# A change to a kernel

A Trainium2 kernel in raw Bass. Each change is traced through the code before it is run; then its result is given, and at the end why.

## The inputs

From the reference program:

~~~python
D_MODEL = 1024
BATCH = 1
SEQ = 256
DEPTH = 2
DEC_BATCH = 8
DEC_SEQ = 8
PAST_LEN = 2048
PAGE_SIZE = 128
D_MIX = D_MODEL
D_SSD = D_MIX // 2
SSD_HEAD_DIM = 64
N_SSD_HEADS = D_SSD // SSD_HEAD_DIM
N_SSD_GROUPS = 2
SSD_HEADS_PER_GROUP = N_SSD_HEADS // N_SSD_GROUPS
D_STATE = 128
CONV_W = 4
CONV_DIM = D_SSD + 2 * N_SSD_GROUPS * D_STATE
D_ATTN = D_MIX - D_SSD
HEAD_DIM = 64
N_Q_HEADS = D_ATTN // HEAD_DIM
N_KV_HEADS = 2
Q_PER_KV = N_Q_HEADS // N_KV_HEADS
KV_DIM = N_KV_HEADS * HEAD_DIM
WINDOW = 128
BLOCK = 128
ROPE_THETA = 10000.0
N_META = 16
META_PAD = (-N_META) % BLOCK
IN_DIM = D_SSD + CONV_DIM + N_SSD_HEADS + D_ATTN + 2 * KV_DIM
D_FF = 2816
N_EXPERTS = 8
TOP_K = 2
MOE_BLOCK = 128
N_DENSE = (DEPTH + 1) // 2
N_MOE = DEPTH // 2
EPS = 1e-6
NEG = -1e30
ATTN_SCALE = HEAD_DIM ** -0.5
kernel_name = 'hymba_ssd_swa_sink_moe_step'
~~~

The reference program's inputs, by name, type and shape:

~~~text
x_prompt: float32 [1, 256, 1024]
x_sample: float32 [8, 8, 1024]
state_ssm: float32 [2, 8, 8, 64, 128]
state_conv: float32 [2, 8, 3, 1024]
cache_meta_k: float32 [2, 8, 16, 2, 64]
cache_meta_v: float32 [2, 8, 16, 2, 64]
cache_win_k: float32 [2, 8, 128, 2, 64]
cache_win_v: float32 [2, 8, 128, 2, 64]
meta_tokens: float32 [16, 1024]
norm_mix_w: float32 [2, 1024]
w_in: float32 [2, 1024, 2312]
conv_w: float32 [2, 4, 1024]
conv_b: float32 [2, 1024]
dt_bias: float32 [2, 8]
a_log: float32 [2, 8]
d_skip: float32 [2, 8]
ssd_norm_w: float32 [2, 512]
q_norm_w: float32 [2, 64]
k_norm_w: float32 [2, 64]
sinks: float32 [2, 8]
attn_norm_w: float32 [2, 512]
w_out: float32 [2, 1024, 1024]
norm_ffn_w: float32 [2, 1024]
w_gate: float32 [1, 1024, 2816]
w_up: float32 [1, 1024, 2816]
w_down: float32 [1, 2816, 1024]
w_router: float32 [1, 1024, 8]
moe_w_gate: float32 [1, 8, 1024, 2816]
moe_w_up: float32 [1, 8, 1024, 2816]
moe_w_down: float32 [1, 8, 2816, 1024]
~~~

## The kernel

This version passes the check below. Parts that the changes do not touch are left out, as marked.

~~~python
from contextlib import ExitStack
import numpy as np
import concourse.bass as bass
from concourse import mybir
F32 = mybir.dt.float32
U32 = mybir.dt.uint32
I32 = mybir.dt.int32
ALU = mybir.AluOpType
ACT = mybir.ActivationFunctionType
AX = mybir.AxisListType
D = 1024
DK = D // 128
LAYERS = 2
META, SEQ = 16, 256
NP = META + SEQ
SB, ST = 8, 8
NT = NP + SB * ST
TILES = ((0, 128), (128, 128), (256, NT - 256))
HEADS, STATE, CONV_W = 8, 128, 4
NPAD = NP + 3 + SB * (ST + 3)
RAWC = NP + (SB + 1) * (ST + 3)
NCONV = NPAD - 3
S0 = NP + 3
WIN = 128
FF = 2816
FC = FF // 128
EXPERTS = 8
SLOTS = 112
ROUTED = NT - META
PASSES = 3
ROWS_OF_RANK = (108, 112, 100, 96, 90, 86, 82, 78)
RANK_AT = (0, 7, 1, 6, 2, 5, 4, 3)
ROWS_AT = tuple(ROWS_OF_RANK[r] for r in RANK_AT)
FIRST_KEY = 4096.0
EPS = 1e-6
NEG = -1e30
# ... lines 37 to 42 stand in the diff
IN_SLABS, OUT_SLABS = 10, 4
FOLDED = (0, 6, 3, 6)
SAMPLE_COLS = ((0, 80, 208), (192, 0, 128))
UPPER = ((0, NT), (128, NT), (256, NT))
UOFF = (0, NT, NT + NT - 128)
UCOLS = NT + (NT - 128) + (NT - 256)
PAIRS = ((0, NP), (128, NP - 128), (256, NT - 256))
POFF = (0, NP, 2 * NP - 128)
PCOLS = 2 * NP - 128 + NT - 256
LOWER = (128, 256, NT)
LOFF = (0, 128, 384)
LCOLS = 128 + 256 + NT
PARAM_ROWS = 64
R_MIX, R_FFN, R_CW, R_CB, R_SSD, R_ATT = 0, 8, 16, 48, 56, 60
def constants():
    t = np.arange(NT)
    seq = np.where(t < NP, 0, 1 + (t - NP) // ST)
    same = seq[:, None] == seq[None, :]
    upper = (same & (t[:, None] <= t[None, :])).astype(np.float32)
    lower = (same & (t[:, None] > t[None, :])).astype(np.float32)
    def rows(a):
        return np.pad(a, ((0, 128 - a.shape[0]), (0, 0)))
    parts = {"ident": np.eye(128, dtype=np.float32)}
    parts["upper"] = np.concatenate([rows(upper[a:a + n, UPPER[i][0]:]) for i, (a, n) in enumerate(TILES)], 1)
    parts["lower"] = np.concatenate([rows(lower[a:a + n, :LOWER[i]]) for i, (a, n) in enumerate(TILES)], 1)
    parts["halves"] = np.kron(np.eye(2), np.ones((64, 64))).astype(np.float32)
    turn = np.zeros((128, 128), np.float32)
    for m in range(128):
        if m % 64 < 32:
            turn[m + 32, m] = -1.0
        else:
            turn[m - 32, m] = 1.0
    parts["turn"] = turn
    pos = np.where(t < NP, t, PAST + (t - NP) % ST).astype(np.float32)
    inv = np.float32(10000.0) ** (-np.arange(32, dtype=np.float32) / np.float32(32))
    ang = (pos[None, :] * inv[np.arange(128) % 32][:, None]).astype(np.float32).astype(np.float64)
    parts["cos"] = np.cos(ang).astype(np.float32)
    parts["sin"] = np.sin(ang).astype(np.float32)
    def mask(ok):
        return rows(np.where(ok, 0.0, NEG).astype(np.float32))
    def prompt(i0, ni, nj):
        i, j = np.arange(i0, i0 + ni)[:, None], np.arange(nj)[None, :]
        return mask((j <= i) & ((j < META) | (i - j < WIN)))
    parts["mask0"] = prompt(0, 128, 128)
    parts["mask1"] = prompt(128, 128, 256)
# ... lines 88 to 97 left out
    parts["expert"] = (np.arange(128)[:, None] % 32 == np.arange(EXPERTS)[None, :]).astype(np.float32)
# ... lines 99 to 116 left out
GROUP = 4
# ... lines 118 to 123 left out
def weight_loads(a, l):
    whole = slice(0, 128)
# ... lines 126 to 128 left out
    rows = w.rearrange("(k p) n -> p k n", p=128)
# ... lines 130 to 132 left out
    for part in range(2):
        slabs.append([(whole, lambda s: s.rearrange("p (k n) -> p k n", k=4), w[512 * part:512 * part + 512, 1544:2056].rearrange("(k p) n -> p k n", p=128))])
# ... lines 135 to 137 left out
    for i in range(2):
        slabs.append([(slice(64 * g, 64 * g + 64), lambda s: s.rearrange("p (k n) -> p k n", k=4),
# ... lines 140 to 159 left out
def hymba_step(nc, a, o):
    fixed = weight_loads(a, 0) + weight_loads(a, 1)
    seen = [0] * RING
    arrives = []
    for n, loads in enumerate(fixed):
        seen[n % RING] += 16 * len(loads)
        arrives.append(seen[n % RING])
    fixed_seen = list(seen)
    FIRST = (0, IN_SLABS + OUT_SLABS + FFN_SLABS)
    MOE0 = len(fixed)
    scope = ExitStack()
    with scope:
# ... lines 172 to 177 left out
        ring = sb("ring", RING * SLAB)
# ... lines 179 to 188 left out
        xg_rows = nc.dram_tensor("xg_rows", [(PASSES * EXPERTS + 1) * SLOTS, D], F32, kind="Internal").ap()
        y_rows = nc.dram_tensor("y_rows", [(PASSES * EXPERTS + 1) * SLOTS, D], F32, kind="Internal").ap()
        crowded = sb("crowded", 1 + EXPERTS, I32)
        order_of = sb("order_of", EXPERTS, U32)
# ... lines 193 to 202 left out
        slots = [ring[:, i * SLAB:(i + 1) * SLAB] for i in range(RING)]
# ... lines 204 to 283 left out
        yT = arena[:, 10864:10864 + DK * SLOTS]
        pick = arena[:, 10864:10864 + 3 * SLOTS].rearrange("p (i s) -> p i s", i=3)
        last_pick = arena[:, 11300:11300 + 3 * SLOTS].rearrange("p (i s) -> p i s", i=3)
        last_rows = arena[0:SLOTS, 8608:8608 + NT]
        xrows = arena[0:SLOTS, 13300:13300 + D]
        blank = arena[0:SLOTS, 10440:10440 + D]
        ysum = arena[:, 14400:14400 + 6 * D].rearrange("p (i c n) -> p i c n", i=3, c=2)
        gsil = [arena[:, 11760 + GROUP * SLOTS * i:11760 + GROUP * SLOTS * (i + 1)] for i in range(2)]
        route = arena[:, 12700:13100]
        w_row = arena[:, 14400:14400 + D]
        ranks = arena[:, 13120:13248]
        logitsT = arena[:, 13300:13300 + NT]
        rstd_t = arena[:, 13110:13113]
        def R(i, n=24, w=8):
            return route[:, i:i + n].rearrange("p (i e) -> p i e", e=w)
        sm = [0]
        def little(n):
            sm[0] += n
            assert sm[0] <= 512
            return small[:, sm[0] - n:sm[0]]
        eps = little(1)
        qkw = [little(1) for _ in range(4)]
        dskip = [little(4) for _ in range(LAYERS)]
        sinks = [little(8) for _ in range(LAYERS)]
        sink_s = [little(2) for _ in range(LAYERS)]
        dtb = [little(8) for _ in range(LAYERS)]
        alog = [little(8) for _ in range(LAYERS)]
        nega = little(8)
        dt = little(24).rearrange("p (i h) -> p i h", i=3)
        dta = little(24).rearrange("p (i h) -> p i h", i=3)
        dw = [little(24) for _ in range(5)]
        cstok = little(24).rearrange("p (i h) -> p i h", i=3)
        wdec = little(24).rearrange("p (i h) -> p i h", i=3)
        sink_c = [little(2) for _ in range(LAYERS)]
        nsink = [little(18) for _ in range(LAYERS)]
        nsink_s = [little(2) for _ in range(LAYERS)]
        nm, es, sums = little(18), little(18), little(18)
        nm_s, es_s, sums_s = little(2), little(2), little(2)
        rstd_y = little(2)
        csrow = rstd[0:8, :]
        ones = sb("ones", 128)
        slab_here = [sem(f"slab_here{i}") for i in range(RING)]
        slab_free = sem("slab_free")
        ident_here, const_here, tokens_here, params_here, small_here, sinks_here = (
            sem(x) for x in ("ident_here", "const_here", "tokens_here", "params_here", "small_here", "sinks_here"))
        conv_rows_here, caches_here, router_here = sem("conv_rows_here"), [sem(f"caches_here{i}") for i in range(2)], sem("router_here")
        h0_here = [sem(f"h0_here{i}") for i in range(4)]
        states_stored, kv_stored, outputs_stored = [sem(f"states_stored{i}") for i in range(2)], sem("kv_stored"), sem("outputs_stored")
        set_up, params_psum = sem("set_up"), sem("params_psum")
        xin_psum, xT_ready = sem("xin_psum"), sem("xT_ready")
        squares_ready, squares_added, sum_psum, rstd_ready, hn_ready = (sem(x) for x in ("squares_ready", "squares_added", "sum_psum", "rstd_ready", "hn_ready"))
        prev_psum, prev_ready = sem("prev_psum"), sem("prev_ready")
        proj_psum, proj_dve, proj_raw, proj_z = sem("proj_psum"), sem("proj_dve"), sem("proj_raw"), sem("proj_z")
        qksq_ready, qksum_psum, qkrstd_ready, qkn_ready, rot_psum, qk_ready = (
            sem(x) for x in ("qksq_ready", "qksum_psum", "qkrstd_ready", "qkn_ready", "rot_psum", "qk_ready"))
        conv_ready, xbc_ready, tail_psum, tail_ready = (sem(x) for x in ("conv_ready", "xbc_ready", "tail_psum", "tail_ready"))
        dt_dve, dt_act, cs_psum, cs_ready, wdec_ready = (
            sem(x) for x in ("dt_dve", "dt_act", "cs_psum", "cs_ready", "wdec_ready"))
        tok_psum, tok_ready, keys_psum, keys_ready = (sem(x) for x in ("tok_psum", "tok_ready", "keys_psum", "keys_ready"))
        tail_cols_ready, qs_ready = sem("tail_cols_ready"), sem("qs_ready")
        score_psum, negmax_ready, exp_ready, probT_psum, probT_even, probT_odd, att_psum = (
            sem(x) for x in ("score_psum", "negmax_ready", "exp_ready", "probT_psum", "probT_even", "probT_odd", "att_psum"))
        c_score_psum, c_negmax_ready, c_exp_ready, c_probT_psum, c_probT_ready, c_few_ready, c_att_psum = (
            sem(x) for x in ("c_score_psum", "c_negmax_ready", "c_exp_ready", "c_probT_psum", "c_probT_ready", "c_few_ready", "c_att_psum"))
        es_ready, ytile_ready, ysq_ready, yscaled, yturn_psum, att_mixed = (
            sem(x) for x in ("es_ready", "ytile_ready", "ysq_ready", "yscaled", "yturn_psum", "att_mixed"))
        s_KT_psum, s_KT_ready, s_score_psum, s_negmax_ready, s_exp_ready, s_prob_ready = (
            sem(x) for x in ("s_KT_psum", "s_KT_ready", "s_score_psum", "s_negmax_ready", "s_exp_ready", "s_prob_ready"))
        s_probT_psum, s_probT_dve, s_probT_act, s_att_psum = (
            sem(x) for x in ("s_probT_psum", "s_probT_dve", "s_probT_act", "s_att_psum"))
        cb_psum, cb_ready, sums_kept, decay_rows_here, decay_exp, M_ready, ypair_psum, y_ready, Bexp_ready = (
            sem(x) for x in ("cb_psum", "cb_ready", "sums_kept", "decay_rows_here", "decay_exp", "M_ready", "ypair_psum", "y_ready", "Bexp_ready"))
        h0T_psum, h0T_act, h0T_dve, xw_ready, pstate_ready, sstate_psum, sstate_ready, half_psum, half_added = (
            sem(x) for x in ("h0T_psum", "h0T_act", "h0T_dve", "xw_ready", "pstate_ready", "sstate_psum", "sstate_ready", "half_psum", "half_added"))
        mixsq_ready, mixsum_psum, mixrstd_ready, mix_ready, out_psum = (
            sem(x) for x in ("mixsq_ready", "mixsum_psum", "mixrstd_ready", "mix_ready", "out_psum"))
        gu_psum, silu_ready, hid_ready, down_psum = sem("gu_psum"), sem("silu_ready"), sem("hid_ready"), sem("down_psum")
        logit_psum, chosen, gates_exp, count_psum, placed = (sem(x) for x in ("logit_psum", "chosen", "gates_exp", "count_psum", "placed"))
        router_ready, raw_psum, raw_kept, xtok_act = (sem(x) for x in ("router_ready", "raw_psum", "raw_kept", "xtok_act"))
        xg_psum, xg_ready = sem("xg_psum"), sem("xg_ready")
        rows_blank, rows_scattered, xrows_here = (sem(x) for x in ("rows_blank", "rows_scattered", "xrows_here"))
        yT_psum, yT_ready, y_psum, ytok_ready, ytok_free, y_stored = (sem(x) for x in ("yT_psum", "yT_ready", "y_psum", "ytok_ready", "ytok_free", "y_stored"))
        y_here = [sem(f"y_here{i}") for i in range(3)]
        xtok_psum, summed, tokens_stored = (sem(x) for x in ("xtok_psum", "summed", "tokens_stored"))
        last_picked, last_psum, last_ready, last_added = (sem(x) for x in ("last_picked", "last_psum", "last_ready", "last_added"))
        dve_step, act_step = sem("dve_step"), sem("act_step")
        def sstate_bank(pr, q):
            return 3 if q and pr < 3 else 0
        block = scope.enter_context(nc.Block())
        first_pass = 0
        def slab(n):
            return slots[n % RING]
        def wait_slab(pe, n):
            pe.wait_ge(slab_here[n % RING], arrives[n])
        @block.sync
        def _(sp):
            xp, xs, mt = a["x_prompt"][0], a["x_sample"].rearrange("b t d -> (b t) d"), a["meta_tokens"]
            sp.dma_start(xtok_in[0:META, 0, :], mt).then_inc(tokens_here, 16)
            sp.dma_start(xtok_in[META:128, 0, :], xp[0:112, :]).then_inc(tokens_here, 16)
            sp.dma_start(xtok_in[:, 1, :], xp[112:240, :]).then_inc(tokens_here, 16)
            sp.dma_start(xtok_in[0:16, 2, :], xp[240:256, :]).then_inc(tokens_here, 16)
            sp.dma_start(xtok_in[16:80, 2, :], xs).then_inc(tokens_here, 16)
            for n, loads in enumerate(fixed):
                if n == 4:
                    sp.dma_start(const[:, 128:], a["const"][:, 128:]).then_inc(const_here, 16)
                if n >= RING:
                    sp.wait_ge(slab_free, n - RING + 1)
                for rows, view, src in loads:
                    sp.dma_start(view(slab(n)[rows, :]), src).then_inc(slab_here[n % RING], 16)
            def expert_rows(k, where):
# ... lines 394 to 400 stand in the diff
                    s = (MOE0 + j) % RING
                    sp.wait_ge(slab_free, k * FFN_SLABS + (MOE0 + j - RING + 1))
                    if j < GU_SLABS:
                        which, k0, nk, c0, cols = gu_slab(j)
                        w = (a["moe_w_gate"], a["moe_w_up"])[which]
                        dst = slots[s].rearrange("p (k n) -> p k n", k=nk)
                        src = w[0, e, 128 * k0:128 * (k0 + nk), c0:c0 + cols].rearrange("(k p) n -> p k n", p=128)
                    else:
                        r0 = 256 * (j - GU_SLABS)
                        dst = slots[s].rearrange("p (r n) -> p r n", r=2)
                        src = a["moe_w_down"][0, e, r0:r0 + 256, :].rearrange("(r p) n -> p r n", p=128)
                    n = dst.shape[1]
                    for i in range(PARTS):
                        if n >= PARTS:
# ... lines 415 to 420 stand in the diff
                    sp.wait_ge(placed, 3)
# ... lines 422 to 428 stand in the diff
                sp.wait_ge(summed, done + 1)
                sp.dma_start(yp[0:112, :], x_tok[META:128, 0, :]).then_inc(tokens_stored, 16)
                sp.wait_ge(summed, done + 2)
                sp.dma_start(yp[112:240, :], x_tok[:, 1, :]).then_inc(tokens_stored, 16)
                sp.wait_ge(summed, done + 3)
                sp.dma_start(yp[240:256, :], x_tok[0:16, 2, :]).then_inc(tokens_stored, 16)
                sp.dma_start(ys, x_tok[16:80, 2, :]).then_inc(tokens_stored, 16)
            outputs(0)
            sp.wait_ge(tokens_stored, 16 * 4)
            with sp.If(fullest > 0):
                expert_rows(EXPERTS - 1, EXPERTS)
                with sp.Fori(1, PASSES) as b:
                    with sp.Fori(0, EXPERTS) as e:
                        expert_slabs(b * EXPERTS + e, e, b * EXPERTS + e + 1)
                outputs(3)
                sp.wait_ge(tokens_stored, 16 * 8)
        @block.gpsimd
        def _(pool):
            pool.memset(ones[:, :], 1.0).then_inc(set_up, 1)
            pool.memset(small[:, :], 0.0).then_inc(set_up, 1)
            pool.wait_ge(set_up, 2)
            pool.memset(eps, EPS).then_inc(set_up, 1)
            with nc.allow_non_contiguous_dma(reason="small tables"):
                def fold_squares(n):
                    sq = squares[n]
                    for k in range(1, FOLDED[n] + 1):
                        pool.wait_ge(squares_ready, DK * n + k + 1)
                        if k > 1:
                            pool.wait_ge(squares_added, sum(FOLDED[:n]) + k - 1)
                        nc.gpsimd.tensor_tensor(sq[:, 0, :], sq[:, 0, :], sq[:, k, :], ALU.add).then_inc(squares_added, 1)
                def sample_caches(l, half):
                    bs = slice(4 * half, 4 * half + 4)
                    pool.dma_start(winK[half], a["cache_win_k"][l, bs].rearrange("b w g d -> w b (g d)")).then_inc(caches_here[half], 16)
                    pool.dma_start(winV[half], a["cache_win_v"][l, bs].rearrange("b w g d -> w b (g d)")).then_inc(caches_here[half], 16)
                def meta_caches(l):
                    pool.dma_start(metK[:, :], a["cache_meta_k"][l].rearrange("b w g d -> (b w) (g d)")).then_inc(caches_here[0], 16)
                    pool.dma_start(metV[:, :, :], a["cache_meta_v"][l].rearrange("(h b) w g d -> (b w) h (g d)", h=2)).then_inc(caches_here[0], 16)
                def load_conv_rows(l):
                    pool.dma_start(conv_rows[0:24, :], a["state_conv"][l].rearrange("b r n -> (b r) n")).then_inc(conv_rows_here, 16)
                def load_tables(l):
                    for g in range(2):
                        half = slice(64 * g, 64 * g + 64)
                        pool.dma_start(qkw[2 * l][half, :], a["k_norm_w"][l].rearrange("(d o) -> d o", o=1)).then_inc(small_here, 16)
                        pool.dma_start(qkw[2 * l + 1][half, :], a["q_norm_w"][l].rearrange("(d o) -> d o", o=1)).then_inc(small_here, 16)
                        pool.dma_start(dskip[l][half, :], a["d_skip"][l][g:8:2].partition_broadcast(64)).then_inc(small_here, 16)
                    pool.dma_start(sinks[l], a["sinks"][l].partition_broadcast(128)).then_inc(small_here, 16)
                    pool.dma_start(dtb[l], a["dt_bias"][l].partition_broadcast(128)).then_inc(small_here, 16)
                    pool.dma_start(alog[l], a["a_log"][l].partition_broadcast(128)).then_inc(small_here, 16)
                load_conv_rows(0)
                pool.wait_ge(set_up, 3)
                pool.wait_ge(xin_psum, 4)
                load_tables(0)
                pool.wait_ge(proj_psum, 1)
                for l in range(LAYERS):
                    if l:
                        pool.wait_ge(hid_ready, 1)
                        load_conv_rows(l)
                        pool.wait_ge(small_here, 16 * 9 * l)
                        load_tables(l)
                        pool.memset(blank[:, :], 0.0).then_inc(set_up, 1)
                        pool.wait_ge(set_up, 4)
                        pool.dma_start(xg_rows.rearrange("(s r) d -> s r d", s=SLOTS), bc(blank, 1, PASSES * EXPERTS + 1)).then_inc(rows_blank, 16)
                        pool.dma_start(y_rows.rearrange("(s r) d -> s r d", s=SLOTS), bc(blank, 1, PASSES * EXPERTS + 1)).then_inc(rows_blank, 16)
# ... lines 492 to 495 left out
                    for kind, src, dst in (("k", a["cache_win_k"], o["s_win_k"]), ("v", a["cache_win_v"], o["s_win_v"])):
                        pool.dma_start(dst[l, :, 0:WIN - ST].rearrange("b w g d -> b w (g d)"),
                                       src[l, :, ST:WIN].rearrange("b w g d -> b w (g d)")).then_inc(outputs_stored, 16)
# ... lines 499 to 531 left out
                    if l:
# ... lines 533 to 537 left out
                        nc.gpsimd.tensor_tensor(router[:, :, 0:EXPERTS], wdt, bc(params[:, r0:r0 + DK], 2, EXPERTS), ALU.mult).then_inc(router_ready, 1)
# ... lines 539 to 564 left out
                def rows_back(rows, paced=False):
                    for i, (t0, n) in enumerate(TILES):
                        for c in range(2):
                            if paced:
                                pool.wait_ge(gu_psum, 2 * FC + 2 * GROUPS * (EXPERTS - 1) + 7 + 2 * i + c)
# ... lines 570 to 572 left out
                for k in range(EXPERTS - 1):
                    expert_rows(k, RANK_AT[k], k)
# ... lines 575 to 577 left out
                with pool.If(fullest > 0):
                    with pool.Fori(1, PASSES) as b:
                        with pool.Fori(0, EXPERTS) as e:
                            expert_rows(b * EXPERTS + e, b * EXPERTS + e, b * EXPERTS + e - 1)
# ... lines 582 to 590 left out
        def _(pe):
            mm = nc.tensor.matmul
            owed = [0]
            def pay(ins):
                if owed[0]:
                    ins.then_inc(slab_free, 1)
                    owed[0] -= 1
                return ins
# ... lines 599 to 604 left out
            def norm_sums(n):
                first = FOLDED[n]
                if first:
                    pe.wait_ge(squares_added, sum(FOLDED[:n + 1]))
                for k in (0, *range(first + 1, DK)):
                    pe.wait_ge(squares_ready, DK * n + k + 1)
                    i = mm(bank[0][:, 0:NT], ones[:, :], squares[n][:, k, :], start=(k == 0), stop=(k == DK - 1))
                    if k < DK - 1:
                        pay(i)
                i.then_inc(sum_psum, 1)
            pe.wait_ge(ident_here, 16)
            pe.wait_ge(set_up, 3)
            pe.wait_ge(tokens_here, 80)
# ... lines 618 to 625 left out
            for l in range(LAYERS):
# ... lines 627 to 634 left out
                def column_chunk(out, w, c0):
                    for k in range(DK):
                        ins = mm(out, w[:, k, c0:c0 + 128], hnT[:, k, :], start=(k == 0), stop=(k == DK - 1))
                        if k < DK - 1:
                            pay(ins)
# ... lines 640 to 654 left out
                for c in range(4):
                    if c >= 2:
                        pe.wait_ge(proj_dve, 7 * l + (2 if c == 2 else 3))
                    for k in range(DK):
# ... lines 659 to 663 left out
                        if k < DK - 1:
                            pay(ins)
                    ins.then_inc(proj_psum, 1)
                    owed[0] += 2 * (c == 3)
                def dense(j, part):
                    if j % 2 == 0 and part == 0:
                        wait_slab(pe, s0 + 4 + j // 2)
                    if part == 0:
                        if j < 2:
                            pe.wait_ge(proj_dve, 7 * l + 6 + j)
                        elif j < 10:
# ... lines 675 to 677 left out
                    for k in range(4 * part, 4 * part + 4):
                        ins = mm(bank[1 + j % 2][:, 0:NT], sl(4 + j // 2)[:, k, 128 * (j % 2):128 * (j % 2) + 128], hnT[:, k, :], start=(k == 0), stop=(k == DK - 1))
                        if k < DK - 1:
                            pay(ins)
                    if part:
                        ins.then_inc(proj_psum, 1)
                        owed[0] += j % 2
                def head_sums(n):
                    pe.wait_ge(const_here, 16)
# ... lines 687 to 695 left out
                def running_sums():
                    pe.wait_ge(dt_dve, 3 * (l + 1))
                    for i, (t0, n) in enumerate(TILES):
                        mm(bank[6][0:8, UPPER[i][0]:NT], dta[0:n, i, :], upper[0:n, UOFF[i]:UOFF[i] + NT - t0], start=(i == 0), stop=(i == 2), skip_group_check=True)
# ... lines 700 to 717 left out
                def scores(hd):
                    c, g = hd // 2, hd % 2
                    h = slice(64 * g, 64 * g + 64)
# ... lines 721 to 736 left out
                def attend(hd):
                    c, g = hd // 2, hd % 2
                    h, cols = slice(64 * g, 64 * g + 64), slice(128 * c + 64 * g, 128 * c + 64 * g + 64)
# ... lines 740 to 746 left out
                def last_scores():
                    pe.wait_ge(keys_ready, 2 * l + 2)
                    pe.wait_ge(qk_ready, 5 * (l + 1))
                    for g in range(2):
                        h = slice(64 * g, 64 * g + 64)
# ... lines 752 to 767 left out
                def attend_last():
# ... lines 769 to 771 left out
                    for g in range(2):
                        h, out = slice(64 * g, 64 * g + 64), bank[7][:, 64 * g:64 * g + 64]
# ... lines 774 to 790 left out
                def sample_scores(half):
# ... lines 792 to 799 left out
                    for g in range(2):
                        h = slice(64 * g, 64 * g + 64)
# ... lines 802 to 825 left out
                def turn_tails(half):
# ... lines 827 to 831 left out
                    for k in range(4 * half, 4 * half + 4):
                        ins = nc.tensor.transpose(bank[7][0:27, 128 * (k % 4):128 * (k % 4) + 128], tail_cols[:, k, :], ident)
                        if k % 4 < 3:
                            pay(ins)
                    ins.then_inc(tail_psum, 1)
                def sample_attend(half):
# ... lines 838 to 840 left out
                    for g in range(2):
                        h, cols = slice(64 * g, 64 * g + 64), slice(128 * g, 128 * g + 128)
                        out = bank[0][h, 128 * half:128 * half + 128]
                        mm(out, metV[:, half, h], sprobT_met[:, cols], start=True, stop=False, skip_group_check=True)
                        mm(out, vtok[0:80, 2, h], sprobT_new[0:80, cols], start=False, stop=False, skip_group_check=True)
                        for b in range(4):
                            ins = mm(out[:, 32 * b:32 * b + 32], winV[half][:, b, h], sprobT_win[:, 128 * g + 32 * b:128 * g + 32 * b + 32],
                                     start=False, stop=(b == 3), skip_group_check=True)
# ... lines 849 to 921 left out
                def outputs_of_pair(pr):
# ... lines 923 to 926 left out
                    for hh in range(2):
                        h = 2 * pr + hh
                        pe.wait_ge(M_ready, 8 * l + h + 1)
                        for j, (j0, nj) in enumerate(TILES):
                            i0, ni = PAIRS[j]
                            mm(Y[64 * hh:64 * hh + 64, i0:i0 + ni], xdt[0:nj, j, 64 * h:64 * h + 64],
                               decay[h % 4][0:nj, POFF[j]:POFF[j] + ni], start=(j == 0), stop=False, skip_group_check=True)
                    pe.wait_ge(h0T_act, n + 1)
                    pe.wait_ge(h0T_dve, n + 1)
                    for b in range(SB):
                        for hh in range(2):
                            ins = mm(Y[64 * hh:64 * hh + 64, NP + 8 * b:NP + 8 * b + 8], h0T[pr % 2][:, b, 64 * hh:64 * hh + 64],
                                     Cgrown[pr % 2][:, hh, 8 * b:8 * b + 8], start=False, stop=(b == SB - 1), skip_group_check=True)
                    ins.then_inc(ypair_psum, 1)
                def attention_part(i, where):
# ... lines 942 to 944 left out
                    for k in range(4):
                        ins = mm(bank[where][:, 0:NT], w[:, k, 128 * (i % 4):128 * (i % 4) + 128], mixT[:, 4 + k, :], start=(k == 0), stop=(k == 3))
                        if k < 3:
                            pay(ins)
# ... lines 949 to 955 left out
                def ssd_part(i, where, ks):
# ... lines 957 to 959 left out
                    for k in ks:
                        ins = mm(bank[where][:, 0:NT], w[:, k, 128 * (i % 4):128 * (i % 4) + 128], mixT[:, k, :], start=(k == 0), stop=(k == 3))
                        if k < 3:
                            pay(ins)
# ... lines 964 to 966 left out
                def raw_logits(ks):
                    for k in ks:
                        j = k % 4
                        ins = mm(bank[3][32 * j:32 * j + 32, 0:NT], router[:, k, :], xT[:, k, :], start=(k < 4), stop=(k >= 4), skip_group_check=True)
# ... lines 971 to 1074 left out
                if l == 0:
                    f0 = IN_SLABS + OUT_SLABS
                    for f in range(FC):
                        for w in range(2):
# ... lines 1079 to 1085 left out
                            for k in range(DK):
# ... lines 1087 to 1089 left out
                                if k < DK - 1:
                                    pay(ins)
                            ins.then_inc(gu_psum, 1)
                            owed[0] += f % 2
                    for half in range(2):
                        for f in range(FC):
# ... lines 1096 to 1100 left out
                            for i in range(4):
# ... lines 1102 to 1108 left out
                                else:
                                    pay(ins)
# ... lines 1111 to 1122 left out
            pe.wait_ge(rstd_ready, 4)
            for i, (t0, n) in enumerate(TILES):
                ins = mm(bank[0][0:n, 400 + i:401 + i], rstd_f[0:1, t0:t0 + n], ones[0:1, 0:1], start=True, stop=True)
            ins.then_inc(count_psum, 1)
            half_rows(0, 1)
            for i in range(3):
                n = TILES[i][1]
                ins = mm(bank[3][:, 0:8], ones[0:n, :], m[0:n, i, :], start=(i == 0), stop=(i == 2))
            ins.then_inc(count_psum, 1)
            half_rows(1, 1)
            pe.wait_ge(xtok_act, 1)
            half_rows(2, 1)
            pe.wait_ge(placed, 1)
            for c in range(DK):
                if c % 4 == 0:
                    pe.wait_ge(xtok_act, 3 + 3 * (c // 4))
                if c == 6:
                    pe.wait_ge(placed, 2)
                for i, (t0, n) in enumerate(TILES):
                    ins = mm(bank[(0, 5, 4, 3)[c // 2]][:, ROWS_AT[0] * (c % 2):ROWS_AT[0] * (c % 2) + ROWS_AT[0]], x_tok[0:n, i, 128 * c:128 * c + 128], pick[0:n, i, 0:ROWS_AT[0]], start=(i == 0), stop=(i == 2))
                    if i < 2:
                        pay(ins)
                if c % 2:
                    ins.then_inc(xg_psum, 1)
            pe.wait_ge(placed, 2)
            def turn_rows(k, rows):
                pe.wait_ge(xrows_here, 16 * k + 16)
                for c in range(DK):
                    ins = nc.tensor.transpose(bank[c // 4][:, rows * (c % 4):rows * (c % 4) + rows], xrows[0:rows, 128 * c:128 * c + 128], ident[0:rows, 0:rows])
                    if c % 4 == 3:
                        ins.then_inc(xg_psum, 1)
                    else:
                        pay(ins)
            def expert_pass(k, rows, rows_next, first=False):
                pe.wait_ge(xg_ready, 2 * k + 2)
                xg = xg_[:, 0:DK * rows].rearrange("p (k s) -> p k s", k=DK)
                hid = hid_[:, 0:FC * rows].rearrange("p (f s) -> p f s", f=FC)
                for g in range(GROUPS):
                    nf = min(GROUP, FC - GROUP * g)
                    if g >= 2:
                        pe.wait_ge(hid_ready, k * GROUPS + (FC + g - 1))
                    elif g == 1 and not first:
                        pe.wait_ge(ytok_ready, 2 * k)
                    for w in range(2):
                        into = bank[((3, 4), (2, 7))[g % 2][w]]
                        held = [4 * g + 2 * w, 4 * g + 2 * w + 1] if nf == GROUP else [WIDE + w]
                        for j in held:
                            which, k0, nk, c0, cols = gu_slab(j)
                            s = (MOE0 + j) % RING
                            pe.wait_ge(slab_here[s], k * (16 * PARTS * FFN_SLABS // RING) + (fixed_seen[s] + 16 * PARTS * (j // RING + 1)))
                            weights = slots[s].rearrange("p (k n) -> p k n", k=nk)
                            for fi in range(nf):
                                for c in range(nk):
                                    for half in range(2):
                                        part, col = slice(64 * half, 64 * half + 64), 128 * fi + 64 * half
                                        ins = mm(into[part, rows * fi:rows * fi + rows], weights[:, c, col:col + 64], xg[:, k0 + c, :],
                                                 start=(k0 + c == 0 and fi == 0), stop=(k0 + c == DK - 1), skip_group_check=True)
                                    if fi < nf - 1 or c < nk - 1:
                                        pay(ins)
                            owed[0] += 1
                        ins.then_inc(gu_psum, 1)
                if first:
                    pe.wait_ge(last_picked, 1)
                    for i, (t0, n) in enumerate(TILES):
                        ins = nc.tensor.transpose(bank[0][0:ROWS_AT[-1], t0:t0 + n], last_pick[0:n, i, 0:ROWS_AT[-1]], ident[0:n, 0:n])
                    ins.then_inc(last_psum, 1)
                for f in range(FC):
                    j = GU_SLABS + f // 2
                    s = (MOE0 + j) % RING
                    if f % 2 == 0:
                        pe.wait_ge(slab_here[s], k * (16 * PARTS * FFN_SLABS // RING) + (fixed_seen[s] + 16 * PARTS * (j // RING + 1)))
                    if f % GROUP == 0:
                        pe.wait_ge(hid_ready, k * GROUPS + (FC + f // GROUP + 1))
                    weights = slots[s].rearrange("p (r n) -> p r n", r=2)[:, f % 2, :]
                    for c in range(DK):
                        for half in range(2):
                            part, col = slice(64 * half, 64 * half + 64), 128 * c + 64 * half
                            ins = mm(bank[5 + c // 4][part, rows * (c % 4):rows * (c % 4) + rows], weights[:, col:col + 64], hid[:, f, :],
                                     start=(f == 0 and c % 4 == 0), stop=(f == FC - 1), skip_group_check=True)
                        if f == FC - 1 and c % 4 == 3:
                            ins.then_inc(yT_psum, 1)
                        elif c < DK - 1:
                            pay(ins)
                    owed[0] += f % 2
                if first:
                    pe.wait_ge(last_ready, 1)
                if rows_next:
                    turn_rows(k, rows_next)
                pe.wait_ge(ytok_free, k + 1)
                pe.wait_ge(yT_ready, 2 * k + 2)
                for c in range(DK):
                    ins = nc.tensor.transpose(bank[(2, 7)[c // 4]][0:rows, 128 * (c % 4):128 * (c % 4) + 128], yT[:, rows * c:rows * c + rows], ident)
                    if c % 4 == 3:
                        ins.then_inc(y_psum, 1)
                    else:
                        pay(ins)
                assert owed[0] == 0
            for k in range(EXPERTS):
                expert_pass(k, ROWS_AT[k], ROWS_AT[k + 1] if k < EXPERTS - 1 else 0, first=(k == 0))
            pe.wait_ge(ytok_ready, 2 * EXPERTS)
            for i, (t0, n) in enumerate(TILES):
                for half in range(2):
                    mm(bank[(3, 4, 5, 6, 2, 7)[2 * i + half]][0:n, :], last_rows[0:ROWS_AT[-1], t0:t0 + n], ytok[0:ROWS_AT[-1], 512 * half:512 * half + 512], start=True, stop=True).then_inc(last_psum, 1)
            pe.wait_ge(placed, 3)
            fullest = pe.value_load(crowded[0:1, 0:1], min_val=0, max_val=8 * NT)
            with pe.If(fullest > 0):
                pe.wait_ge(last_added, 3)
                pe.wait_ge(summed, 3)
                turn_rows(EXPERTS - 1, SLOTS)
                with pe.Fori(1, PASSES) as b:
                    with pe.Fori(0, EXPERTS) as e:
                        expert_pass(b * EXPERTS + e, SLOTS, SLOTS)
        @block.scalar
        def _(act):
            step = [0]
            def link(ins):
                step[0] += 1
                ins.then_inc(act_step, 1)
                act.wait_ge(act_step, step[0])
# ... lines 1242 to 1246 left out
            with nc.allow_non_contiguous_dma(reason="small tables"):
                act.dma_start(ident, a["const"][:, 0:128]).then_inc(ident_here, 16)
                prow = conv_[:, 128:256]
                for l in range(LAYERS):
                    r = PARAM_ROWS * l
                    def row(r0, n, src):
                        act.dma_start(prow[r + r0:r + r0 + n, :], src).then_inc(params_here, 16)
# ... lines 1254 to 1274 left out
            for l in range(LAYERS):
# ... lines 1276 to 1294 left out
                def raw_chunk(j):
# ... lines 1296 to 1298 left out
                    src = bank[1 + j % 2]
                    f(raw[:, j, 3:NP + 3], src[:, 0:NP], ACT.Copy)
                    f(raw[:, j, S0:NPAD].rearrange("p (b t) -> p b t", t=ST + 3)[:, :, 3:ST + 3],
                      src[:, NP:NT].rearrange("p (b t) -> p b t", t=ST), ACT.Copy).then_inc(proj_raw, 1)
# ... lines 1303 to 1470 left out
            def expert_pass(k, rows, rows_next):
                for g in range(GROUPS):
                    nf = min(GROUP, FC - GROUP * g)
                    act.wait_ge(gu_psum, 2 * k * GROUPS + (2 * FC + 2 * g + 1))
                    act.wait_ge(hid_ready, k * GROUPS + (FC + g - 1))
                    f(gsil[g % 2][:, 0:nf * rows], bank[(3, 2)[g % 2]][:, 0:nf * rows], ACT.Silu).then_inc(silu_ready, 1)
# ... lines 1477 to 1488 left out
            for k in range(EXPERTS):
                expert_pass(k, ROWS_AT[k], ROWS_AT[k + 1] if k < EXPERTS - 1 else 0)
            act.wait_ge(placed, 3)
            fullest = act.value_load(crowded[0:1, 0:1], min_val=0, max_val=8 * NT)
            with act.If(fullest > 0):
                rows_turned(EXPERTS - 1, SLOTS)
                with act.Fori(1, PASSES) as b:
                    with act.Fori(0, EXPERTS) as e:
                        expert_pass(b * EXPERTS + e, SLOTS, SLOTS)
        @block.vector
        def _(dve):
# ... lines 1500 to 1517 left out
            for l in range(LAYERS):
# ... lines 1519 to 1567 left out
                def turned(n):
                    t = tmp2[n % 2]
                    dve.wait_ge(const_here, 16)
# ... lines 1571 to 1718 left out
                def weighted(pr):
                    cols = slice(128 * pr, 128 * pr + 128)
# ... lines 1721 to 1844 left out
            v.tensor_scalar(nowhere, is_meta, float(2 * EXPERTS), None, ALU.mult)
            link(v.tensor_tensor(route[:, 300:316], ident[:, 0:META], iota[:, 0:META], ALU.mult))
            link(v.tensor_reduce(route[:, 395:396], route[:, 300:316], AX.X, ALU.add))
            for c in range(2):
                ins = v.tensor_scalar(aside[:, c:c + 1], is_meta, float(PASSES * EXPERTS * SLOTS + META * c), route[:, 395:396], ALU.mult, ALU.add)
# ... lines 1850 to 1892 left out
            v.tensor_copy(crowded[0:1, 1:1 + EXPERTS], order_of[0:1, :])
# ... lines 1894 to 1903 left out
            v.tensor_scalar(is_last, rank, float(RANK_AT[-1]), None, ALU.is_equal)
# ... lines 1905 to 1912 left out
            for b in range(1, PASSES):
                link(v.tensor_scalar(over, slot0, float(SLOTS * b), float(SLOTS * (EXPERTS - 1)), ALU.is_ge, ALU.mult))
# ... lines 1915 to 1949 left out
            def expert_pass(k, rows, rows_next, first=False, last=False):
                for g in range(GROUPS):
                    nf = min(GROUP, FC - GROUP * g)
                    dve.wait_ge(silu_ready, k * GROUPS + (FC + g + 1))
                    dve.wait_ge(gu_psum, 2 * k * GROUPS + (2 * FC + 2 * g + 2))
                    v.tensor_tensor(hid_[:, GROUP * rows * g:GROUP * rows * g + nf * rows], gsil[g % 2][:, 0:nf * rows], bank[(4, 7)[g % 2]][:, 0:nf * rows], ALU.mult).then_inc(hid_ready, 1)
# ... lines 1956 to 1958 left out
                if first:
# ... lines 1960 to 1967 left out
            for k in range(EXPERTS):
                expert_pass(k, ROWS_AT[k], ROWS_AT[k + 1] if k < EXPERTS - 1 else 0, first=(k == 0), last=(k == EXPERTS - 1))
            for i, (t0, n) in enumerate(TILES):
                for half in range(2):
                    dve.wait_ge(last_psum, 2 + 2 * i + half)
                    cols = slice(512 * half, 512 * half + 512)
# ... lines 1974 to 1979 left out
            with dve.If(fullest > 0):
                rows_turned(EXPERTS - 1, SLOTS)
                with dve.Fori(1, PASSES) as b:
                    with dve.Fori(0, EXPERTS) as e:
                        expert_pass(b * EXPERTS + e, SLOTS, SLOTS)
                rows, main, past = route[:, 384:390], route[:, 360:366], route[:, 366:372]
                link(v.tensor_scalar(main, rows, float(EXPERTS * SLOTS), None, ALU.is_lt))
                link(v.tensor_scalar(past, rows, float(-RANK_AT[-1] * SLOTS), None, ALU.add))
# ... lines 1988 to 2010 left out
    arrays, ins, outs = {}, {}, {}
# ... lines 2012 to 2014 left out
        ins[name] = nc.dram_tensor(f"in_{name}", x.shape, F32, kind="ExternalInput").ap()
# ... lines 2016 to 2022 left out
~~~

## The check

Each version is built for the chip and then run in the instruction-level simulator with its race detector on. The run must end, and the outputs must be finite and agree with the reference within bounds. A version can fail by a data race, a semaphore race, a deadlock, NaN or inf, wrong values, a read of memory that it has not written, or a refusal by the build. The simulator fills memory that was never written with NaN and refuses most reads of bytes that still belong to an earlier tile.

## Change 1, to the kernel above

~~~diff
--- before.py
+++ after.py
@@ -37,6 +37,7 @@
 PAST = 2048
 RING, SLAB = 11, 2048
 PARTS = 4
+UNDER_WAY = 8
 GU_SLABS = FC
 DOWN_SLABS = FC // 2
 FFN_SLABS = GU_SLABS + DOWN_SLABS
@@ -394,7 +395,14 @@
                 sp.wait_ge(rows_scattered, 16 * 3 * 2)
                 sp.wait_ge(xg_psum, 2 * k + 4)
                 sp.dma_start(xrows, xg_rows.rearrange("(k s) d -> k s d", s=SLOTS)[where]).then_inc(xrows_here, 16)
-            def expert_slabs(k, e, rows_at):
+            def paced_by(k, j, i, first):
+                back = PARTS * j + i - UNDER_WAY
+                jb, ib = back // PARTS, back % PARTS
+                if first and jb < 0:
+                    return
+                s = (MOE0 + jb) % RING
+                sp.wait_ge(slab_here[s], k * (16 * PARTS * FFN_SLABS // RING) + (fixed_seen[s] + 16 * PARTS * (jb // RING) + 16 * (ib + 1)))
+            def expert_slabs(k, e, rows_at, first=False):
                 for j in range(FFN_SLABS):
                     if j == 18 and rows_at is not None:
                         expert_rows(k, rows_at)
@@ -415,6 +423,7 @@
                             part = (slice(0, 128), slice(n // PARTS * i, n // PARTS * (i + 1)), slice(0, dst.shape[2]))
                         else:
                             part = (slice(0, 128), slice(i // 2, i // 2 + 1), slice(512 * (i % 2), 512 * (i % 2) + 512))
+                        paced_by(k, j, i, first)
                         sp.dma_start(dst[part], src[part]).then_inc(slab_here[s], 16)
             for k in range(EXPERTS):
                 if k:
@@ -422,7 +431,7 @@
                     e = sp.value_load(crowded[0:1, 1 + RANK_AT[k]:2 + RANK_AT[k]], min_val=0, max_val=EXPERTS - 1)
                 else:
                     e = 0
-                expert_slabs(k, e, RANK_AT[k + 1] if k < EXPERTS - 1 else None)
+                expert_slabs(k, e, RANK_AT[k + 1] if k < EXPERTS - 1 else None, first=(k == 0))
             fullest = sp.value_load(crowded[0:1, 0:1], min_val=0, max_val=8 * NT)
             yp, ys = o["y_prompt"][0], o["y_sample"].rearrange("b t d -> (b t) d")
             def outputs(done):
~~~

### Trace

1. The hunks, in order:
   - Hunk 1 adds the constant `UNDER_WAY = 8`.
   - Hunk 2 adds `paced_by(k, j, i, first)`, which waits on the sync queue on `slab_here[s]`, and gives `expert_slabs` a parameter `first=False`.
   - Hunk 3 calls `paced_by(k, j, i, first)` before each part DMA of an expert slab, just before `sp.dma_start(dst[part], src[part]).then_inc(slab_here[s], 16)`.
   - Hunk 4 passes `first=(k == 0)` from the static expert loop. The dynamic loop's call is unchanged, so it has `first=False`.
   - No buffer, PSUM bank or shape changes.

2. Constants. `GU_SLABS = FC` = 22 and `DOWN_SLABS` = 11, so `FFN_SLABS` = 33. `RING` = 11 gives three slabs per ring slot per expert. Each slab is sent as `PARTS` = 4 DMAs of +16, so it adds 64 to its slot's semaphore. One expert adds 192 to every slot's semaphore, and `16 * PARTS * FFN_SLABS // RING` = 2112 // 11 = 192 agrees.

3. Index arithmetic, first trips. For k=0, j=0, i=0, `back` = -8, `jb` = -2 and `ib` = 0, and `first` makes it return. The same holds through j=1, i=3, where `back` = -1 and `jb` = -1. For j=2, i=0, `back` = 0, `jb` = 0 and `ib` = 0. The wait is then on slot `MOE0 % 11` for `fixed_seen[s] + 0 + 16`. Since 8 is a multiple of 4, `ib` always equals i and `jb` equals j-2.

4. Middle and last trips. For k=0, j=18, i=2, `jb` = 16 and `ib` = 2. The value is `fixed_seen[s] + 64 * 1 + 48`, the second round's third part, which is the right numeric total. For j=32, i=3, `jb` = 30 and `ib` = 3, giving `fixed_seen[s] + 128 + 64` = +192, the full third round.

5. Does the negative `jb` name the wrong slot or round for k > 0? For k=1, j=0, i=0, `jb` = -2 and `jb // RING` = -1. The value is 192 + `fixed_seen[s]` - 64 + 16 = `fixed_seen[s]` + 144. The slab meant is j=31 of expert 0: round 31 // 11 = 2, so 128 + 16 = 144. The slot agrees too, because -2 and 31 differ by 33, a multiple of 11. This closes.

6. Dynamic loop. `expert_slabs(b * EXPERTS + e, e, ...)` makes k a register expression. The new value is k times 192 plus an integer, the same form as the tensor queue's `k * (16 * PARTS * FFN_SLABS // RING) + (...)`. At b=1, e=0, k=8 and `jb` = -2 refers to expert 7's slab 31, which was issued before the `If`. The numbers hold.

7. Can the new waits deadlock? Each one asks for a total reached by DMAs that this same queue has already issued: `back` is eight parts before the current one. Those DMAs wait on nothing after issue, because the Trainium skill's DMA page says the DMA engines do not wait on semaphores. At j=2, i=0 the slot has received all four parts of slab 0, so +64 is coming and +16 is reachable. The existing `slab_free` wait is unchanged. No cycle is formed.

8. Which increments can meet the wait? The state just before j=2, i=0 of k=0 is as follows. Slab 0's parts 0, 1, 2 and 3 have been issued, all with `.then_inc(slab_here[s], 16)` on one semaphore, and nothing in the printed lines of `expert_slabs` separates them. Slab 1's four parts are on the next slot's semaphore. The new line waits for `fixed_seen[s] + 16 * (0 + 1)`, that is 16 of the 64 coming.

9. Part 0 is the one meant. Is it ordered before part 1? The same queue issued both, but issue order is not completion order. The Trainium skill's DMA page states that completion is not FIFO per issuing engine. It also says that two DMAs in flight sharing one semaphore let a wait pass on the later one's early increments. Part 1 may supply the 16, or part 3, or a mixture of single increments from several. So the wait at +16 is met by different increments.

10. Do the three earlier paced trips order the parts afterwards? At j=2, i=1 the wait is +32 with all four of slab 0's parts possibly in flight, which is ambiguous again. At i=2 it is +48, the same. Only at i=3 is it +64, the whole slab and therefore unambiguous. Three of every four new waits are thus partial totals over a group of concurrent DMAs.

11. Could an earlier wait already prove part 0 complete at j=2, i=0? Between j=0 and j=2 the sync queue has only `sp.wait_ge(slab_free, k * FFN_SLABS + (MOE0 + j - RING + 1))`. For j=2 that asks for count `MOE0` - 8, meaning slabs up to index `MOE0` - 9 have been released. Slab `MOE0` has not been consumed by then, so this implies nothing about its parts. The suspicion stays open and is confirmed.

12. Comparison with the other DMA waits printed. `pe.wait_ge(tokens_here, 80)` takes all five loads together. `wait_slab` uses `arrives[n]`, the full count of a slab. The tensor queue's expert waits use `16 * PARTS * (j // RING + 1)`, again whole slabs. `pool.wait_ge(small_here, 16 * 9 * l)` drains the group before more are issued. `y_here`, `h0_here` and `caches_here` are split into several semaphores. Each of these printed DMA waits asks for a complete group. The new one is of a different kind.

13. Does the ambiguity touch data? The sync queue uses the new wait only to limit how many loads are out. The slot overwrite remains guarded by `slab_free`, and the tensor queue reads only after the full +64. The next round's increments on that slot come only after its release. So weights and outputs would still be right, and no data race or wrong value follows.

14. Weighing. The arithmetic, the slots and the loop carry are right, deadlock is excluded, and memory ordering is as before. The one fault is that `sp.wait_ge(slab_here[s], ... + 16 * (ib + 1))` for `ib` 0 to 2 waits on an intermediate total of a semaphore shared by four unordered DMAs. It is first met at k=0, j=2, i=0. It does not depend on routing data. The forecast is that the race detector reports a semaphore race there. What remains uncertain is whether the detector treats DMAs of one issuing queue as ordered.

Verdict before the run: it fails with a semaphore race (chance of passing: 14 in 100).

### Result

The version failed with a semaphore race.

~~~text
SemaphoreRace: SP (I-188) waits for semaphore $106 slab_here6 >= 96, which can be met by SP (I-177) (incremented it to 96) and also by SP (I-180) (incremented it to 144): on hardware the wait may pass after either.
~~~

## Trying a fix

Steps 8 to 10 found this. SP (I-188) asks `slab_here6` for 96, the slot's first 16 of 64; I-177 made it 96 and I-180, bringing it to 144, may land sooner. The same line's totals for `ib` 1 and 2 share the fault. Each wait must count a whole slab.

~~~diff
--- before.py
+++ after.py
@@ -397,10 +397,9 @@
                 sp.dma_start(xrows, xg_rows.rearrange("(k s) d -> k s d", s=SLOTS)[where]).then_inc(xrows_here, 16)
             def paced_by(k, j, i, first):
-                back = PARTS * j + i - UNDER_WAY
-                jb, ib = back // PARTS, back % PARTS
-                if first and jb < 0:
+                jb = j - UNDER_WAY // PARTS
+                if i or (first and jb < 0):
                     return
                 s = (MOE0 + jb) % RING
-                sp.wait_ge(slab_here[s], k * (16 * PARTS * FFN_SLABS // RING) + (fixed_seen[s] + 16 * PARTS * (jb // RING) + 16 * (ib + 1)))
+                sp.wait_ge(slab_here[s], k * (16 * PARTS * FFN_SLABS // RING) + (fixed_seen[s] + 16 * PARTS * (jb // RING + 1)))
             def expert_slabs(k, e, rows_at, first=False):
                 for j in range(FFN_SLABS):
~~~

Before a slab's first part, the queue now waits for all four parts of the slab two back, so at most eight expert-slab parts stay under way. The slot's next increments are issued after that wait and cannot meet it early. For `k` > 0 and `jb` = -2 the total is `k` times 192 plus `fixed_seen[s]`, the previous expert's full count. All counted DMAs are already issued, so no cycle forms. A fault in left-out lines is the remaining risk. Chance of passing: 93 in 100.

The patched version passed the check.

The run confirms that whole-slab totals clear the race; it tested both edits together and no chip ran the patched version. The patch cures the fault and keeps the cap of eight expert-slab parts. It gives up pacing by single part: at `i` = 0 it waits for four parts, where the failing version meant one, so at most four expert-slab parts are still under way when it goes on to issue the next. `UNDER_WAY` is now in effect rounded down to a multiple of `PARTS`, and below `PARTS` the wait would ask for parts not yet issued. The printed code shows no other place to mend.

## Why change 1 failed

An increment that a wait did not count is safe when it is ordered after the wait, or after the increments that the wait counted. The other parts of the same slab are neither. The rule is the checker's, and it agrees with the Trainium skill's DMA page. Before the change, every printed wait on `slab_here` took a whole slab's total.

On a chip the wait would only pace loosely: `slab_free` guards overwriting and the tensor queue still waits for all 64, so by the printed code only the checker objects (not run).

The trace in hindsight. The forecast was right. Steps 8 and 9 decided it, and step 11 rightly found no earlier wait that proves part 0 landed. The doubt in step 14, whether the detector treats DMAs of one issuing queue as ordered, is settled: here it does not. Steps 5 to 7, on the slots, the carry over experts and the absence of a cycle, fit the patched version, which keeps the slot arithmetic and passed. Step 13's claim that the data stay right in the failing version follows from the printed guards but was not run.

To carry over. When a change adds a wait on a DMA semaphore to pace loads, check that every increment its value does not count is ordered after the wait, or after the increments that it counts; a partial total over several DMAs in flight that nothing orders names none of them, even when one queue issued them all.
